# A change to a kernel

A Trainium2 kernel in raw Bass. Each change is traced through the code before it is run; then its result is given, and at the end why.

## The inputs

From the reference program:

~~~python
D_MODEL = 1024
BATCH = 1
SEQ = 256
DEPTH = 1
DEC_BATCH = 8
DEC_SEQ = 1
PAST_LEN = 1024
PAGE_SIZE = 128
ATT_HEADS = 8
ATT_HD = D_MODEL // ATT_HEADS
ATT_W = ATT_HEADS * ATT_HD
ROT_DIM = ATT_HD // 4
ROPE_THETA = 500000.0
MOBA_BLOCK = 256
MOBA_TOPK = 3
Q_BLOCK = 64
ML_HEADS = 4
ML_HD = D_MODEL // ML_HEADS
ML_W = ML_HEADS * ML_HD
ML_CHUNK = 64
EPS = 1e-6
SPLIT_SIZES = (ATT_W, ATT_W, ATT_W, ATT_W, ML_W, ML_W, ML_W, ML_W, ML_W, D_MODEL, D_MODEL, ML_HEADS, ML_HEADS)
PROJ_W = 4 * ATT_W + 5 * ML_W + 2 * D_MODEL + 2 * ML_HEADS
kernel_name = 'moba_mlstm_parallel_hybrid_step'
_drawn_inputs = setup_inputs
def setup_inputs(seed: int = 0) -> dict:
    key = jax.random.key(seed)
    ks = jax.random.split(key, 20)
    n_pages = PAST_LEN // PAGE_SIZE
    n_used = DEC_BATCH * n_pages
    n_pool = (n_used * 5) // 4
    nrm = jax.random.normal
    page_table = jax.random.permutation(ks[0], n_pool)[:n_used].reshape(DEC_BATCH, n_pages).astype(jnp.int32)
    b_gates = jnp.concatenate([0.1 * nrm(ks[1], (DEPTH, ML_HEADS)), 3.0 + 0.5 * nrm(ks[2], (DEPTH, ML_HEADS))], axis=-1)
    return {
        'x_prompt': nrm(ks[3], (BATCH, SEQ, D_MODEL), jnp.float32),
        'x_sample': nrm(ks[4], (DEC_BATCH, DEC_SEQ, D_MODEL), jnp.float32),
        'cache_k': nrm(ks[5], (DEPTH, n_pool, PAGE_SIZE, ATT_HEADS, ATT_HD), jnp.float32),
        'cache_v': nrm(ks[6], (DEPTH, n_pool, PAGE_SIZE, ATT_HEADS, ATT_HD), jnp.float32),
        'page_table': page_table,
        'state_mlstm_C': 0.05 * nrm(ks[7], (DEPTH, DEC_BATCH, ML_HEADS, ML_HD, ML_HD), jnp.float32),
        'state_mlstm_n': 0.1 * nrm(ks[8], (DEPTH, DEC_BATCH, ML_HEADS, ML_HD), jnp.float32),
        'state_mlstm_m': 0.5 * nrm(ks[9], (DEPTH, DEC_BATCH, ML_HEADS), jnp.float32),
        'norm_w': 1.0 + 0.02 * nrm(ks[10], (DEPTH, D_MODEL), jnp.float32),
        'w_in': nrm(ks[11], (DEPTH, D_MODEL, PROJ_W), jnp.float32) * D_MODEL ** -0.5,
        'b_gates': b_gates,
        'q_norm_w': 1.0 + 0.02 * nrm(ks[12], (DEPTH, ATT_HD), jnp.float32),
        'k_norm_w': 1.0 + 0.02 * nrm(ks[13], (DEPTH, ATT_HD), jnp.float32),
        'mh_norm_w': 1.0 + 0.02 * nrm(ks[14], (DEPTH, ML_HD), jnp.float32),
        'w_proj_attn': nrm(ks[15], (DEPTH, ATT_W, D_MODEL), jnp.float32) * ATT_W ** -0.5,
        'w_proj_mlstm': nrm(ks[16], (DEPTH, ML_W, D_MODEL), jnp.float32) * ML_W ** -0.5,
        'w_out': nrm(ks[17], (DEPTH, D_MODEL, D_MODEL), jnp.float32) * D_MODEL ** -0.5,
    }
def setup_inputs(seed=0):
    import zlib
    import numpy as np
    out = dict(_drawn_inputs(seed))
    spreads = {}
    factors = {'cache_k': 3.907,
     'cache_v': 3.163,
     'q_norm_w': 8.0,
     'k_norm_w': 7.568,
     'mh_norm_w': 23.896}
    for name, (base, spread) in spreads.items():
        noise = np.random.default_rng([zlib.crc32(name.encode()), seed]).standard_normal(out[name].shape)
        drawn = base * np.exp(spread * noise) if base else spread * noise
        out[name] = __import__('jax').numpy.asarray(drawn.astype(out[name].dtype))
    for name, factor in factors.items():
        out[name] = (out[name] * factor).astype(out[name].dtype)
    return out
~~~

## The kernel

This version passes the check below. Parts that the changes do not touch are left out, as marked.

~~~python
from contextlib import ExitStack
import numpy as np
import concourse.bass as bass
from concourse import mybir
F32 = mybir.dt.float32
F32R = mybir.dt.float32r
I32 = mybir.dt.int32
ALU = mybir.AluOpType
ACT = mybir.ActivationFunctionType
AX = mybir.AxisListType
ds = bass.ds
P = 128
LO = 32
D = 1024
SEQ = 256
NB = 8
T = SEQ + NB
KC = D // P
HEADS = 8
HD = 128
MH = 4
MHD = 256
EC = MHD // P
PAST = 1024
PAGE = 128
PAGES = PAST // PAGE
BLOCK = 256
PPB = BLOCK // PAGE
NBLK = PAST // BLOCK
TOPK = 3
ROT = HD // 4
THETA = 500000.0
EPS = 1e-6
SCALE = HD ** -0.5
BIG = 1e30
AQ, AK, AV, AZ, MQ, MK, MV, MO, MZ, GA, GM, GATES = (D * i for i in range(12))
GROUPS = [AK, MQ, MK, MV, AV, MO, AZ, MZ]
CHUNKS = 2 * len(GROUPS)
WRAW = 3
WSPLIT = 4
AHEAD = 3
LOW = AHEAD - 1
KSLOTS = 4
VSLOTS = 6
CSLOTS = NB
JOBS = 4
BLANKS = 6
C_ID, C_ONE, C_EPS, C_PICK, C_PICKB, C_FIRST = 0, 128, 256, 257, 273, 288
C_BACK, C_MASK, C_TRIT, C_COS, C_SIN, C_RANK, C_END = (
    288, 416, 800, 928, 928 + T, 928 + 2 * T, 928 + 2 * T + 32)
GW = LO + MH
VG = 4
VW = D // VG
VC = 32
BODY = JOBS * CHUNKS
LAST = BODY + 5 * KC
START, PERIOD = 2, 9
SUMS, SELECT, SHIFT, EXP, VALUES, TOTAL, GATHER, COLUMNS, OUT = 9, 10, 11, 12, 13, 15, 20, 21, 22
def due(g, lag):
    b, left = divmod(g - START - lag, PERIOD)
    return b if left == 0 and 0 <= b < NB else None
def key_page(g):
    b, pg = divmod(g - START, PERIOD)
    return b * PAGES + pg if 0 <= b < NB and pg < PAGES else None
def value_pair(g):
    for p in range(PAGES // 2):
        b = due(g, VALUES + 2 * p)
        if b is not None:
            return b, p
    return None
class Chain:
    def __init__(self, eng, sem):
        self.eng, self.sem, self.n = eng, sem, 0
    def link(self, ins):
        self.n += 1
        ins.then_inc(self.sem, 1)
        self.eng.wait_ge(self.sem, self.n)
    def step(self, ins):
        self.n += 1
        ins.then_inc(self.sem, 1)
    def join(self):
        self.eng.wait_ge(self.sem, self.n)
def build(nc, a, o):
    ctx = ExitStack()
    with ctx:
        def sb(name, shape, dt=F32):
            return ctx.enter_context(nc.sbuf_tensor(name, shape, dt))
        def sem(name):
            return ctx.enter_context(nc.semaphore(name))
# ... lines 90 to 98 left out
        qT = sb("qT", [P, HEADS, T])
# ... lines 100 to 114 left out
        kT = sb("kT", [P, 2, T])
        sga = nc.alloc_sbuf_tensor_at("sga", [P, KC, T], F32, offset=sga_at)
        sgm_at = nc.sbuf_base
        rs = sb("rs", [P, 2, T])
# ... lines 119 to 129 left out
        hT = sb("hT", [P, 2, T])
# ... lines 131 to 153 left out
        mstate = sb("mstate", [NB, MH])
        msnew = sb("msnew", [NB, MH])
        gexp = sb("gexp", [NB, 3 * MH, NB])
        bcg = sb("bcg", [P, 3, MH, NB])
        nT = sb("nT", [P, MH, EC, NB])
        qmask = sb("qmask", [P, EC, NB * VC])
        qprod = sb("qprod", [P, 2, EC, NB])
        kc = sb("kc", [P, EC, NB])
        sst = sb("sst", [P, 5, NB])
        svt = sb("svt", [P, EC, NB])
        qcs = sb("qcs", [P, MHD])
        ssx = sb("ssx", [P, 3, 4])
        nm = sb("nm", [P, 2, 2])
        rsum = sb("rsum", [P, 2, 2])
        mrs = sb("mrs", [P, T])
        swapped = sb("swapped", [2 * LO, 2, T])
        pj = [ctx.enter_context(nc.psum_tensor(f"pj{i}", [P, 512], F32)) for i in range(2)]
        wk = [ctx.enter_context(nc.psum_tensor(f"wk{i}", [P, 512], F32)) for i in range(4)]
        pa = [ctx.enter_context(nc.psum_tensor(f"pa{i}", [P, 512], F32)) for i in range(2)]
        pv, small = pa
        page_sums = [small[:, 64 * i:64 * (i + 1)] for i in range(2)]
        acc_out = [small[:, 128 + HEADS * i:128 + HEADS * (i + 1)] for i in range(2)]
        state_out = wk[3][:, SEQ:SEQ + EC * NB]
        ident = cst[:, C_ID:C_ID + P]
        ones = cst[:, C_ONE:C_ONE + P]
        back = cst[:, C_BACK:C_BACK + P]
        mask3 = cst[:, C_MASK:C_MASK + 384]
        triT = cst[:, C_TRIT:C_TRIT + P]
        cos = cst[:, C_COS:C_COS + T]
        sin = cst[:, C_SIN:C_SIN + T]
        room = cst[:, C_RANK:C_RANK + 32].rearrange("p (n h) -> p n h", n=NBLK)
        normw, qkw, mhw = cols[:, 0:KC], cols[:, KC:KC + 2], cols[:, KC + 2:KC + 2 + EC]
        epsc = cst[:, C_EPS:C_EPS + 1]
        pick = cst[:, C_PICK:C_PICK + 2 * HEADS].rearrange("p (c h) -> p c h", c=2)
# ... lines 188 to 213 left out
        q_spread, row_spread = sem("q_spread"), sem("row_spread")
        wload = [sem(f"wload{i}") for i in range(WRAW)]
        whi_ready, wlo_ready = sem("whi_ready"), sem("wlo_ready")
        kload = [sem(f"kload{i}") for i in range(KSLOTS)]
        vload = [sem(f"vload{i}") for i in range(VSLOTS)]
        cload = [sem(f"cload{i}") for i in range(CSLOTS // 2)]
        cstore = [sem(f"cstore{i}") for i in range(CSLOTS // 2)]
        k_used, v_used = sem("k_used"), sem("v_used")
        dve_step, act_step = sem("dve_step"), sem("act_step")
        gate_ps, gate_raw, gate_e, gate_ln = sem("gate_ps"), sem("gate_raw"), sem("gate_e"), sem("gate_ln")
        lf_ready, rows_ready, gtr_ps, wN_in, wN_ready, gexp_ready, bcg_ps = (
            sem("lf_ready"), sem("rows_ready"), sem("gtr_ps"), sem("wN_in"), sem("wN_ready"), sem("gexp_ready"), sem("bcg_ps"))
        xss_ps, xrs, qs_ps, q_ready, qs_ready, boot_done = (
            sem("xss_ps"), sem("xrs"), sem("qs_ps"), sem("q_ready"), sem("qs_ready"), sem("boot_done"))
        xhi_ready, xlo_ready = sem("xhi_ready"), sem("xlo_ready")
        swap_ready, swap_read = sem("swap_ready"), sem("swap_read")
        proj, norm_ps, mktr_ps, st_ps, mvtr_ps, g_ps, avtr_ps, den_ps, num_ps = (
            sem(n) for n in "proj norm_ps mktr_ps st_ps mvtr_ps g_ps avtr_ps den_ps num_ps".split())
        qc_ps, vbc_ps, cn_ps, l_ps, pv_ps, sc_ps, acct_ps, ptr_ps, pvh_ps, hst_ps, mln_ps = (
            sem(n) for n in "qc_ps vbc_ps cn_ps l_ps pv_ps sc_ps acct_ps ptr_ps pvh_ps hst_ps mln_ps".split())
        evac, rs_ready, w_ready, fade_ready, prob_ready, cn_ready, att_exp, sig_ready, pT_ready, sqh_ready, mrs_ready = (
            sem(n) for n in "evac rs_ready w_ready fade_ready prob_ready cn_ready att_exp sig_ready pT_ready sqh_ready mrs_ready".split())
        kT_ready, mk_ready, wl_ready, mv_ready, qm_ready, sw_ready, vnat_ready, g_read, mx_ready = (
            sem(n) for n in "kT_ready mk_ready wl_ready mv_ready qm_ready sw_ready vnat_ready g_read mx_ready".split())
        va_ready, h_ready, pm_ready, c_ready, l_read, accr_ready, smax_ready, acc_ready, p_ready, qc_read, hs_ready, attg_ready, hst_read, hmo_ready, mlg_ready, nso_ready, silu_ready = (
            sem(n) for n in "va_ready h_ready pm_ready c_ready l_read accr_ready smax_ready acc_ready p_ready qc_read hs_ready attg_ready hst_read hmo_ready mlg_ready nso_ready silu_ready".split())
        mvlo_ready, rsum_ready = sem("mvlo_ready"), sem("rsum_ready")
        table_load, gmax_ready = sem("table_load"), sem("gmax_ready")
        st_k, st_v, st_c, st_n, st_ns, st_misc, st_y = (sem(n) for n in "st_k st_v st_c st_n st_ns st_misc st_y".split())
        ep_ps, ep_act, ep_dve, ep_y, xres_load, ywk = sem("ep_ps"), sem("ep_act"), sem("ep_dve"), sem("ep_y"), sem("xres_load"), sem("ywk")
        sg_ready, a2_hi, a2_lo, mrg_hi, mrg_lo = sem("sg_ready"), sem("a2_hi"), sem("a2_lo"), sem("mrg_hi"), sem("mrg_lo")
        q_dram = nc.dram_tensor("q_dram", (NB, D), F32, kind="Internal").ap()
        rows_dram = nc.dram_tensor("rows_dram", (MH, 2 * SEQ), F32, kind="Internal").ap()
        block = ctx.enter_context(nc.Block())
        @block.sync
        def _(sp):
            def load_w(n):
                if n >= WRAW:
                    sp.wait_ge(wlo_ready, 2 * (n - WRAW + 1))
                sp.dma_start(wraw[:, n % WRAW].rearrange("p k c -> p (k c)"), a["weights"][n]).then_inc(wload[n % WRAW], 16)
            def load_states(j, h):
                if j:
                    sp.wait_ge(cstore[h], 16 * j)
                sp.dma_start(cslot[:, 2 * h:2 * h + 2].rearrange("p b c e -> p (b c e)"),
                             a["states"][j, :, 2 * h * EC * MHD:2 * (h + 1) * EC * MHD]).then_inc(cload[h], 16)
            def load_queries(n):
                load_w(n)
            for part in (0, 2):
                sp.dma_start(xT[:, 2 * part:2 * part + 2, :].rearrange("p k t -> p (k t)"),
                             a["tokens"][:, 2 * part * T:2 * (part + 1) * T]).then_inc(boot_x[part], 16)
            sp.dma_start(cst[:, 0:C_FIRST], a["consts"][:, 0:C_FIRST]).then_inc(boot_c, 16)
            sp.dma_start(cols[:, :], a["columns"]).then_inc(boot, 16)
# ... lines 266 to 298 left out
        def _(pool):
# ... lines 300 to 310 left out
            def page(cache, tile, s, used):
                phys = pool.value_load(ptab[0:1, ds(s, 1)], min_val=0, max_val=cache.shape[1] - 1)
                pool.wait_ge(used, s + 1)
                src = cache[0, ds(phys, 1)].rearrange("o t h d -> t (o h d)")
                return pool.dma_start(tile, src)
            def keys(s):
                page(a["cache_k"], kpages[:, s % KSLOTS, :], s, k_used).then_inc(kload[s % KSLOTS], 16)
            def values(s):
                page(a["cache_v"], vpages[:, s % VSLOTS, :], s, v_used).then_inc(vload[s % VSLOTS], 16)
            def queries(b):
                if b >= 2:
                    pool.wait_ge(k_used, KSLOTS + PAGES * (b - 1))
                pool.dma_start(qbc[0:1, b % 2, :], q_dram[b:b + 1, :]).then_inc(q_row[b % 2], 16)
            def spread_queries(b):
                pool.wait_ge(q_row[b % 2], 16 * ((b + 1) // 2))
                nc.gpsimd.partition_broadcast(qbc[:, b % 2, :], qbc[0:1, b % 2, :]).then_inc(q_spread, 1)
            def decay_rows(j):
                if j:
                    pool.wait_ge(n_ps, j)
                    pool.wait_ge(va_ready, j)
                    pool.wait_ge(h_ready, j)
                pool.dma_start(wt[0:1, 0:SEQ], rows_dram[j:j + 1, 0:SEQ]).then_inc(row_load, 16)
                pool.dma_start(emt[0:1, :], rows_dram[j:j + 1, SEQ:2 * SEQ]).then_inc(row_load, 16)
            def spread_rows(j):
                pool.wait_ge(row_load, 32 * (j + 1))
                nc.gpsimd.partition_broadcast(wt[:, 0:SEQ], wt[0:1, 0:SEQ]).then_inc(row_spread, 1)
                nc.gpsimd.partition_broadcast(emt, emt[0:1, :]).then_inc(row_spread, 1)
# ... lines 338 to 354 left out
            for g in range(LAST):
                b = due(g, SELECT)
                if b is not None:
                    pool.wait_ge(mx_ready, b + 1)
                    nc.gpsimd.partition_all_reduce(gm[:, b % 2, :], mx[:, b % 2, :], P, bass.bass_isa.ReduceOp.max).then_inc(gmax_ready, 1)
                s = key_page(g)
                if s is not None:
# ... lines 362 to 377 left out
        def _(pe):
            mm = nc.tensor.matmul
            def tr(out, in_, rows_):
                return nc.tensor.transpose(out, in_, ident[0:rows_, 0:rows_])
# ... lines 382 to 425 left out
            def norm_sums(ss, i):
                mm(ss[:, 0:T], ones, sq[:, i, :], start=True, stop=True).then_inc(norm_ps, 1)
# ... lines 428 to 438 left out
            def query_rows(bank, first):
                for h in range(first, first + 4):
                    last = mm(bank[0:NB, (h - first) * P:(h - first + 1) * P], qT[:, h, SEQ:T], back, start=True, stop=True)
                last.then_inc(qs_ps, 1)
            def keys_side(j, i):
                if i in (1, 3):
                    n = i // 2
                    pe.wait_ge(evac, HEADS + j * CHUNKS + n + 1)
                    if n == 0:
                        pe.wait_ge(c_ready, NB * j - 2) if j else pe.wait_ge(q_ready, HEADS)
                    else:
                        pe.wait_ge(c_ready, NB * j) if j else pe.wait_ge(qs_ready, 2)
                    norm_sums(wk[2 * n], n)
                if i in (4, 6):
                    n = i // 2 - 2
                    pe.wait_ge(kT_ready, 2 * j + n + 1)
                    mm(wk[n][:, 0:P], qT[:, 2 * j + n, 0:P], kT[:, n, 0:P], start=True, stop=True)
                    mm(wk[n][:, P:384], qT[:, 2 * j + n, P:SEQ], kT[:, n, 0:SEQ], start=True, stop=True).then_inc(sc_ps, 1)
                if i in (8, 10):
                    n = i // 2 - 4
# ... lines 459 to 480 left out
            def states_side(j, i):
                if i == 6:
                    pe.wait_ge(evac, HEADS + j * CHUNKS + 6)
                    pe.wait_ge(kT_ready, 2 * j + 2)
                    for t in range(2):
                        for n in range(2):
# ... lines 487 to 598 left out
            def beside(g):
                if g == 0:
                    pe.wait_ge(q_ready, HEADS)
                    query_rows(pa[1], 0)
                    query_rows(wk[2], 4)
# ... lines 604 to 624 left out
            def sample_tokens():
                pe.wait_ge(ep_dve, 1)
                mm(wk[0][:, 0:64], ones, epi[:, 0, :], start=True, stop=True).then_inc(ep_ps, 1)
# ... lines 628 to 647 left out
        def _(act):
            A = nc.scalar.activation
            ch = Chain(act, act_step)
            act.sem_inc(mrs_ready, 1)
            for part in (1, 3):
                act.dma_start(xT[:, 2 * part:2 * part + 2, :].rearrange("p k t -> p (k t)"),
                              a["tokens"][:, 2 * part * T:2 * (part + 1) * T]).then_inc(boot_x[part], 16)
            nc.scalar.preload_act_table_set("natural_log_exp_and_others")
            for half in range(2):
                act.wait_ge(boot_x[2 * half], 16)
                part = slice(4 * half, 4 * half + 2)
                A(xsq[:, part], xT[:, part], ACT.Square).then_inc(xsq_act, 1)
            act.wait_ge(boot_c, 16)
            act.wait_ge(xss_ps, 1)
            ch.link(A(rs[:, 0, :], wk[0][:, 0:T], ACT.Ln, scale=1.0 / D, bias=epsc))
            A(rs[:, 0, :], rs[:, 0, :], ACT.Exp, scale=-0.5).then_inc(xrs, 1)
            def split_hi(n):
                pair = n // 2
                act.wait_ge(wload[pair % WRAW], 16 * (pair // WRAW + 1))
                if n >= WSPLIT:
                    act.wait_ge(proj, n + 1 - WSPLIT)
                A(w2[:, n % WSPLIT, 0], wraw[:, pair % WRAW, :, (n % 2) * P:(n % 2 + 1) * P], ACT.Copy).then_inc(whi_ready, 1)
            split_hi(0)
            for p in range(KC // 2):
                act.wait_ge(xn_ready, 2 * p + 2)
                A(xn2[:, 0, 2 * p:2 * p + 2, :], xT[:, 2 * p:2 * p + 2, :], ACT.Copy).then_inc(xhi_ready, 1)
            split_hi(1)
            act.wait_ge(gate_ps, 1)
            for g in range(2):
                A(gr[:, g, :], pa[0][g * LO:g * LO + MH, 0:T], ACT.Identity, bias=bg[g * LO:g * LO + MH, :]).then_inc(gate_raw, 1)
            split_hi(2)
            def head_copy(n, dst, w, i, turn):
                act.wait_ge(proj, n + 1)
                ch.step(A(dst, pj[n % 2][:, 0:T], ACT.Copy, scale=w))
                A(sq[:, i, :], pj[n % 2][:, 0:T], ACT.Square).then_inc(evac, 1)
                ch.join()
                act.wait_ge(swap_read, max(0, turn - 1))
                A(swapped[0:LO, i, :], dst[LO:2 * LO], ACT.Copy)
                A(swapped[LO:2 * LO, i, :], dst[0:LO], ACT.Copy).then_inc(swap_ready, 1)
            def inv_rms(ss, dst, width):
                ch.link(A(dst, ss, ACT.Ln, scale=1.0 / width, bias=epsc))
                return A(dst, dst, ACT.Exp, scale=-0.5)
            for h in range(HEADS + 1):
                if h == 0:
                    act.wait_ge(boot, 16)
                    head_copy(h, qT[:, h, :], qkw[:, 0:1], h % 2, h)
                    split_hi(h + AHEAD)
                    act.wait_ge(gate_e, 1)
                    ch.link(A(gr[:, 3, :], gr[:, 3, :], ACT.Exp))
                    A(gr[:, 3, :], gr[:, 3, :], ACT.Ln, bias=1.0).then_inc(gate_ln, 1)
                elif h < HEADS:
                    split_hi(h + AHEAD)
                    if h >= 2:
                        act.wait_ge(norm_ps, h - 1)
                    head_copy(h, qT[:, h, :], qkw[:, 0:1], h % 2, h)
                if h >= 1:
                    g = h - 1
                    act.wait_ge(norm_ps, g + 1)
                    if g >= 2:
                        act.wait_ge(q_ready, g - 1)
                    inv_rms(wk[2 * (g % 2)][:, 0:T], rs[:, g % 2, :], HD).then_inc(rs_ready, 1)
            def fade_states(j, pair):
                act.wait_ge(qc_ps, j + 1)
                for b in (2 * pair, 2 * pair + 1):
                    A(cslot[:, b], cslot[:, b], ACT.Copy, scale=bcg[:, 0, j, b:b + 1]).then_inc(fade_ready, 1)
            def store_states(j, h):
                act.wait_ge(c_ready, NB * j + 2 * h + 2)
                act.dma_start(o["C_s"][j, :, 2 * h * EC * MHD:2 * (h + 1) * EC * MHD],
                              cslot[:, 2 * h:2 * h + 2].rearrange("p b c e -> p (b c e)")).then_inc(cstore[h], 16)
            def cache_probs(b):
                act.wait_ge(pm_ready, b + 1)
                A(probs[:, b % 2], probs[:, b % 2], ACT.Exp, scale=SCALE).then_inc(prob_ready, 1)
            def gather(b):
                act.wait_ge(v_used, VSLOTS + PAGES * (b + 1))
                act.wait_ge(acct_ps, b)
                A(accr[:, :], pv[:, 0:VW], ACT.Copy).then_inc(accr_ready, 1)
            def output_gate(j):
                act.wait_ge(evac, HEADS + (j + 1) * CHUNKS)
                A(zsig[:, 1], zraw[:, 1], ACT.Sigmoid).then_inc(sig_ready, 1)
                act.wait_ge(mln_ps, j + 1)
                act.wait_ge(mlg_ready, j)
                inv_rms(wk[3][:, 0:T], mrs[:, :], MHD).then_inc(mrs_ready, 1)
            for g in range(BODY):
# ... lines 731 to 735 left out
                if i in (2, 4):
                    n2 = i // 2 - 1
                    act.wait_ge(kT_ready, 2 * j)
                    act.wait_ge(norm_ps, HEADS + 2 * j + n2 + 1)
                    inv_rms(wk[2 * n2][:, 0:T], rs[:, n2, :], HD).then_inc(rs_ready, 1)
                if i in (8, 10):
                    n2 = i // 2 - 4
                    act.wait_ge(rsum_ready, 2 * j + n2 + 1)
                    A(att[:, n2, 0:P], att[:, n2, 0:P], ACT.Copy, scale=rsum[:, n2, 0:1])
                    A(att[:, n2, P:384], att[:, n2, P:384], ACT.Copy, scale=rsum[:, n2, 1:2]).then_inc(p_ready, 1)
                if i in (6, 8):
                    n2 = i // 2 - 3
# ... lines 748 to 754 left out
                if i == 7:
                    act.wait_ge(mktr_ps, j + 1)
                    A(mk_nat[:, :, :].rearrange("p t c -> p (t c)"), wk[2][:, :], ACT.Copy).then_inc(mk_ready, 1)
                if i == 9:
                    act.wait_ge(mvtr_ps, 2 * j + 1)
                    A(mv_nat[:, :, :].rearrange("p t c -> p (t c)"), wk[2][:, :], ACT.Copy).then_inc(mv_ready, 1)
                if i == 10:
                    act.wait_ge(mv_ready, 2 * j + 1)
# ... lines 763 to 768 left out
                    A(mvs, wk[3][0:NB, 0:MHD], ACT.Copy)
                    A(mvs2[0:NB, :], wk[3][0:NB, 0:MHD], ACT.Copy).then_inc(mv_ready, 1)
                    act.wait_ge(st_n, 16 * j)
                    A(nnew[:, :], wk[3][0:1, MHD:2 * MHD], ACT.Copy).then_inc(n_ready, 1)
                if i in (9, 11):
                    n2 = (i - 9) // 2
                    act.wait_ge(ptr_ps, 2 * j + n2 + 1)
                    A(pT[:, n2, :], wk[0][:, 0:384], ACT.Copy).then_inc(pT_ready, 1)
                if i == 11:
                    fade_states(j, 0)
                    act.wait_ge(avtr_ps, j + 1)
                    act.wait_ge(st_v, 16 * j)
                    A(v_nat[:, :, :].rearrange("p t c -> p (t c)"), wk[2][:, :], ACT.Copy).then_inc(vnat_ready, 1)
                if i == 12:
                    act.wait_ge(evac, n)
                    A(zraw[:, 2], zraw[:, 2], ACT.Sigmoid).then_inc(sig_ready, 1)
                    fade_states(j, 1)
                    act.wait_ge(cn_ps, j + 1)
                    A(cnew[:, :, :].rearrange("p c e -> p (c e)"), wk[2][:, :], ACT.Copy).then_inc(cn_ready, 1)
                if i in (13, 15):
                    fade_states(j, 2 if i == 13 else 3)
                if i == 14:
                    act.wait_ge(hmo_ready, j + 1)
                    A(sq[:, :, :], hT[:, :, :], ACT.Square).then_inc(sqh_ready, 1)
                    act.wait_ge(evac, n)
                    A(zsig[:, 0], zraw[:, 0], ACT.Sigmoid).then_inc(sig_ready, 1)
                b = due(g, EXP)
                if b is not None:
                    cache_probs(b)
                b = due(g, GATHER)
                if b is not None:
                    gather(b)
                if i < 2:
                    act.wait_ge(st_k, 16 * j)
                    act.wait_ge(mln_ps, j)
                    head_copy(n, kT[:, i, :], qkw[:, 1:2], i, HEADS + 2 * j + i)
                else:
                    dst = (mqT, mkT, rawT, vT)[i // 2 - 1][:, i % 2, :] if i < 10 else zraw[:, (2, 0, 1)[i // 2 - 5], i % 2, :]
                    act.wait_ge(proj, n + 1)
                    A(dst, pj[n % 2][:, 0:T], ACT.Copy, scale=MHD ** -0.5 if i // 2 == 2 else 1.0).then_inc(evac, 1)
                split_hi(n + AHEAD)
                if i == 1:
                    act.wait_ge(wl_ready, j + 1)
                    u = [uT[:, t, j:j + 1] for t in range(2)]
                    A(emt, emt, ACT.Exp)
                    A(wt[:, 0:SEQ], wt[:, 0:SEQ], ACT.Exp, bias=u[0])
                    A(wt[:, SEQ:384], wt[:, SEQ:384], ACT.Exp, bias=u[1]).then_inc(w_ready, 1)
                if i == 0 and j:
                    output_gate(j - 1)
                if g == 1:
                    act.dma_start(o["m_p"], gr[:, 4, SEQ - 1:SEQ]).then_inc(st_misc, 16)
                    act.dma_start(o["m_s"][0], msnew[:, :]).then_inc(st_misc, 16)
                if i == 6:
                    act.wait_ge(kT_ready, 2 * j + 2)
                    act.dma_start(o["k_p"][j], kT[:, :, 0:SEQ]).then_inc(st_k, 16)
                if i == 12:
                    act.wait_ge(vnat_ready, j + 1)
# ... lines 826 to 838 left out
            for i in range(5 * KC):
# ... lines 840 to 854 left out
                if i in (3, 5):
# ... lines 856 to 858 left out
                    part = slice(0, 4) if i == 3 else slice(4, 8)
                    A(mlg2[:, 0, part], mlg[:, part, :], ACT.Copy).then_inc(a2_hi, 1)
                if i == 5:
                    act.wait_ge(ep_dve, 1)
# ... lines 863 to 867 left out
                if i == 14:
                    act.wait_ge(ep_dve, 3)
                    A(epi[:, 4:6, :], epi[:, 4:6, :], ACT.Exp, scale=SCALE).then_inc(ep_act, 1)
                if i in (16, 17):
                    act.wait_ge(proj, HEADS + BODY + 2 * KC)
                    part = slice(0, 4) if i == 16 else slice(4, 8)
                    A(att2[:, 0, part, 0:SEQ], qT[:, part, 0:SEQ], ACT.Copy).then_inc(a2_hi, 1)
                if m < 2:
                    act.wait_ge(proj, n + 1)
                    A((sga, sgm)[m][:, c, :], banks[i % 4][:, 0:T], ACT.Sigmoid).then_inc(sg_ready, 1)
                elif m == 3:
                    act.wait_ge(ywk, KC + c + 1)
                    A(mrg2[:, 0, c, :], sgm[:, c, :], ACT.Copy).then_inc(mrg_hi, 1)
        @block.vector
        def _(dve):
            V = nc.vector
            ch = Chain(dve, dve_step)
            def split_lo(n):
                dve.wait_ge(whi_ready, n + 1)
                q, slot, half = n % WSPLIT, (n // 2) % WRAW, n % 2
                V.tensor_tensor(w2[:, q, 1], wraw[:, slot, :, half * P:(half + 1) * P], w2[:, q, 0], ALU.subtract).then_inc(wlo_ready, 1)
            dve.sem_inc(v_used, VSLOTS)
            for half in range(2):
                dve.wait_ge(boot_x[2 * half + 1], 16)
                part = slice(4 * half + 2, 4 * half + 4)
                ch.link(V.tensor_tensor(xsq[:, part], xT[:, part], xT[:, part], ALU.mult))
                dve.wait_ge(xsq_act, half + 1)
                V.tensor_tensor(xsq[:, part], xsq[:, part], xsq[:, 4 * half:4 * half + 2], ALU.add).then_inc(xsq_dve, 1)
            dve.wait_ge(boot, 16)
            dve.wait_ge(xrs, 1)
            dve.sem_inc(k_used, KSLOTS)
            def x_lo(p):
                dve.wait_ge(xhi_ready, p + 1)
                V.tensor_tensor(xn2[:, 1, 2 * p:2 * p + 2, :], xT[:, 2 * p:2 * p + 2, :], xn2[:, 0, 2 * p:2 * p + 2, :],
                                ALU.subtract).then_inc(xlo_ready, 2)
            for k in range(KC):
                V.scalar_tensor_tensor(out=xT[:, k, :], in0=xT[:, k, :], scalar=normw[:, k:k + 1], in1=rs[:, 0, :],
                                       op0=ALU.mult, op1=ALU.mult).then_inc(xn_ready, 1)
            split_lo(0)
            dve.wait_ge(xn_ready, KC)
            for p in range(KC // 2):
                x_lo(p)
            dve.wait_ge(blank, 6)
            ch.step(V.memset(gpad[:, NBLK:, :], 3.0e38))
            ch.step(V.memset(pairs[:, :, 0:NBLK - 1, :], 0.0))
            dve.wait_ge(gate_raw, 2)
            V.scalar_tensor_tensor(out=gr[:, 3, :], in0=gr[:, 1, :], scalar=-1.0, in1=gr[:, 1, :], op0=ALU.mult, op1=ALU.min).then_inc(gate_e, 1)
            for n in range(1, AHEAD):
                split_lo(n)
            def rope_norm(x, r, i, done, turn):
                part = slice(0, 2 * LO)
                dve.wait_ge(swap_ready, turn + 1)
                V.tensor_tensor(hT[part, 0, :], swapped[:, i, :], sin[part], ALU.mult).then_inc(swap_read, 1)
                ch.link(V.tensor_tensor(x[part], x[part], cos[part], ALU.mult))
                dve.wait_ge(swap_read, turn + 1)
                ch.link(V.tensor_tensor(x[part], x[part], hT[part, 0, :], ALU.add))
                V.tensor_tensor(x, x, r, ALU.mult).then_inc(done, 1)
            for h in range(HEADS):
                if h + AHEAD < HEADS + LOW:
                    split_lo(h + AHEAD)
                if h == 1:
                    dve.wait_ge(gate_ln, 1)
                    ch.link(V.tensor_scalar(gr[:, 1, :], gr[:, 1, :], 0.0, None, ALU.min))
                    ch.link(V.tensor_tensor(gr[:, 1, :], gr[:, 1, :], gr[:, 3, :], ALU.subtract))
                    ch.link(V.tensor_tensor_scan(gr[:, 3, 0:SEQ], ones[0:MH, 0:1].broadcast_to([MH, SEQ]), gr[:, 1, 0:SEQ], 0.0, ALU.mult, ALU.add))
                if h == 2:
                    ch.link(V.tensor_tensor(gr[:, 2, 0:SEQ], gr[:, 0, 0:SEQ], gr[:, 3, 0:SEQ], ALU.subtract))
                    ch.link(V.tensor_tensor_scan(gr[:, 5, 0:SEQ], ones[0:MH, 0:1].broadcast_to([MH, SEQ]), gr[:, 2, 0:SEQ], 0.0, ALU.mult, ALU.max))
                    ch.link(V.tensor_tensor(gr[:, 4, 0:SEQ], gr[:, 3, 0:SEQ], gr[:, 5, 0:SEQ], ALU.add))
                if h == 3:
                    ch.step(V.tensor_scalar(rows[:, 0, :], gr[:, 5, 0:SEQ], -1.0, None, ALU.mult))
                    ch.link(V.tensor_scalar(rows[:, 1, :], gr[:, 4, 0:SEQ], -1.0, None, ALU.mult))
                    dve.sem_inc(rows_ready, 1)
                dve.wait_ge(boot_r, 16)
                dve.wait_ge(rs_ready, h + 1)
                rope_norm(qT[:, h, :], rs[:, h % 2, :], h % 2, q_ready, h)
                dve.wait_ge(q_ready, h + 1)
            ch.step(V.tensor_copy(qTs[:, :, :], qT[:, :, SEQ:T]))
            def opening(g):
                if g == 0:
                    dve.wait_ge(row_put, 16)
                    for half in range(2):
                        dve.wait_ge(qs_ps, half + 1)
                        V.tensor_copy(qs[:, half * 512:(half + 1) * 512], (pa[1], wk[2])[half][0:NB, :]).then_inc(qs_ready, 1)
                    dve.wait_ge(gtr_ps, 1)
                    ch.step(V.tensor_copy(uT[:, :, :], pa[0][:, 0:2 * MH]))
                    ch.link(V.tensor_copy(gN[:, 0:2, :], pa[0][0:NB, 2 * MH:4 * MH]))
                    dve.wait_ge(boot_n, 32)
                    ch.link(V.tensor_tensor(gN[:, 2, :], gN[:, 1, :], mstate[:, :], ALU.add))
                    ch.link(V.tensor_tensor(msnew[:, :], gN[:, 2, :], gN[:, 0, :], ALU.max))
                    ch.step(V.tensor_tensor(gN[:, 3, :], gN[:, 2, :], msnew[:, :], ALU.subtract))
                    ch.step(V.tensor_tensor(gN[:, 4, :], gN[:, 0, :], msnew[:, :], ALU.subtract))
                    V.tensor_scalar(gN[:, 5, :], msnew[:, :], -1.0, None, ALU.mult).then_inc(wN_in, 1)
                if g == 2:
                    dve.wait_ge(wN_ready, 1)
                    V.tensor_tensor(gexp[:, :, :], wN[:, :, :].rearrange("p g h -> p (g h)").unsqueeze(2).broadcast_to([NB, 12, NB]),
                                    ident[0:NB, 0:NB].unsqueeze(1).broadcast_to([NB, 12, NB]), ALU.mult).then_inc(gexp_ready, 1)
                if g == 6:
                    dve.wait_ge(bcg_ps, 1)
                    ch.link(V.tensor_copy(bcg[:, :, :, :], pa[0][:, 64:160]))
                    dve.sem_inc(boot_done, 1)
            def score_page(s):
                b, pg = s // PAGES, s % PAGES
                if pg == 0:
                    dve.wait_ge(q_spread, b + 1)
                dve.wait_ge(kload[s % KSLOTS], 16 * (s // KSLOTS + 1))
                for h in range(HEADS):
                    k = kpages[:, s % KSLOTS, h * HD:(h + 1) * HD]
                    last = V.tensor_tensor_reduce(k, k, qbc[:, b % 2, h * HD:(h + 1) * HD], 1.0, 0.0, ALU.mult, ALU.add,
                                                  sco[:, b % 2, pg, h:h + 1])
                last.then_inc(k_used, 1)
            def select(b):
                odd = b % 2
                g4 = gpad[:, 0:NBLK]
                dve.wait_ge(g_ps, b + 1)
                V.tensor_reduce(g4, page_sums[odd].rearrange("p (n q h) -> p n h q", n=NBLK, q=PPB), AX.X, ALU.add).then_inc(g_read, 1)
                dve.wait_ge(g_read, b + 1)
                ch.link(V.tensor_tensor(wins, g4.unsqueeze(1).broadcast_to([P, NBLK - 1, NBLK, HEADS]), others, ALU.is_ge))
# ... lines 986 to 989 left out
                ch.link(V.tensor_tensor(s4, s4, cap[:, :, :].unsqueeze(2).broadcast_to([P, NBLK, PPB, HEADS]), ALU.min))
                V.tensor_reduce(mx[:, odd, :], sco[:, odd].rearrange("p a h -> p h a"), AX.X, ALU.max).then_inc(mx_ready, 1)
            def cache_side(g):
                b = due(g, SELECT)
# ... lines 994 to 996 left out
                if b is not None:
                    dve.wait_ge(gmax_ready, b + 1)
                    if b >= 2:
                        dve.wait_ge(l_ps, b - 1)
                        dve.wait_ge(v_used, VSLOTS + PAGES * (b - 1))
                    ch.step(V.tensor_copy(gmax[:, b, :], gm[:, b % 2, :]))
                    V.tensor_tensor(probs[:, b % 2], sco[:, b % 2],
                                    gm[:, b % 2, :].unsqueeze(1).broadcast_to([P, PAGES, HEADS]), ALU.subtract).then_inc(pm_ready, 1)
                b = due(g, TOTAL + 1)
                if b is not None:
                    dve.wait_ge(l_ps, b + 1)
                    V.tensor_reduce(lsum[:, b, :], page_sums[b % 2].rearrange("p (a h) -> p h a", a=PAGES), AX.X, ALU.add).then_inc(l_read, 1)
                b = due(g, OUT)
                if b is not None:
                    dve.wait_ge(acct_ps, b + 1)
                    V.tensor_copy(accS[:, b, :], acc_out[b % 2]).then_inc(acc_ready, 1)
            def keys_side(j, i):
                if i in (2, 4):
                    n = i // 2 - 1
                    dve.wait_ge(rs_ready, HEADS + 2 * j + n + 1)
                    dve.wait_ge(mlg_ready, j)
                    rope_norm(kT[:, n, :], rs[:, n, :], n, kT_ready, HEADS + 2 * j + n)
                    dve.wait_ge(kT_ready, 2 * j + n + 1)
                    if n == 1:
                        ch.step(V.tensor_copy(kTs[:, 2 * j:2 * j + 2, :], kT[:, :, SEQ:T]))
                if i in (5, 7):
                    n = i // 2 - 2
                    dve.wait_ge(sc_ps, 2 * j + n + 1)
                    dve.wait_ge(ptr_ps, 2 * j)
                    ch.step(V.tensor_tensor_reduce(att[:, n, 0:P], wk[n][:, 0:P], mask3[:, 0:P], 1.0, -3.0e38, ALU.add, ALU.max, nm[:, n, 0:1]))
                    ch.link(V.tensor_tensor_reduce(att[:, n, P:384], wk[n][:, P:384], mask3[:, P:384], 1.0, -3.0e38, ALU.add, ALU.max, nm[:, n, 1:2]))
                    V.tensor_scalar(nm[:, n, :], nm[:, n, :], -SCALE, None, ALU.mult).then_inc(smax_ready, 1)
                if i in (7, 9):
                    n = i // 2 - 3
                    dve.wait_ge(att_exp, 2 * j + n + 1)
                    V.reciprocal(rsum[:, n, :], rsum[:, n, :]).then_inc(rsum_ready, 1)
                if i == 10:
# ... lines 1034 to 1044 left out
            def new_states(j, bs):
                for b in bs:
                    dve.wait_ge(fade_ready, NB * j + b + 1)
                    dve.wait_ge(vbc_ps, 4 * j + b // 2 + 1)
                    row = (wk[0], wk[3], wk[0], wk[2])[b // 2][:, b % 2 * MHD:(b % 2 + 1) * MHD]
                    for d in range(EC):
                        last = V.scalar_tensor_tensor(out=cslot[:, b, d, :], in0=row, scalar=kc[:, d, b:b + 1], in1=cslot[:, b, d, :],
                                                      op0=ALU.mult, op1=ALU.add)
                    last.then_inc(c_ready, 1)
            def states_side(j, i):
                if i == 0:
                    dve.wait_ge(row_spread, 2 * (j + 1))
                    ch.step(V.tensor_tensor(wt[:, 0:P], wt[:, 0:P], triT, ALU.add))
                    V.tensor_tensor(wt[:, SEQ:384], wt[:, P:SEQ], triT, ALU.add).then_inc(wl_ready, 1)
                if i == 6:
                    dve.wait_ge(evac, HEADS + j * CHUNKS + 6)
# ... lines 1061 to 1066 left out
                    ch.link(V.tensor_tensor(nT[:, j, :, :], nT[:, j, :, :], bcg[:, 0, j, :].unsqueeze(1).broadcast_to([P, EC, NB]), ALU.mult))
                    V.tensor_tensor(nT[:, j, :, :], nT[:, j, :, :], kc[:, :, :], ALU.add).then_inc(nso_ready, 1)
                if i == 8:
                    dve.wait_ge(st_ps, j + 1)
# ... lines 1071 to 1086 left out
                if i == 10:
                    dve.wait_ge(mv_ready, 2 * j + 2)
                    V.tensor_tensor(mvs2[LO:LO + NB, :], mvs, mvs2[0:NB, :], ALU.subtract).then_inc(mvlo_ready, 1)
                if i == 11:
                    dve.wait_ge(den_ps, j + 1)
# ... lines 1092 to 1108 left out
                if i == 13:
                    dve.wait_ge(sig_ready, 3 * j + 1)
                    ch.join()
                    V.tensor_tensor(hT[:, :, :], hT[:, :, :], zraw[:, 2], ALU.mult).then_inc(hmo_ready, 1)
                if i == 15:
                    new_states(j, (4, 5))
            def round_end(j):
                new_states(j, (6, 7))
            def round_close(j):
                dve.wait_ge(sig_ready, 3 * j + 3)
                ch.step(V.tensor_tensor(zraw[:, 1], zraw[:, 1], zsig[:, 1], ALU.mult))
                dve.wait_ge(mrs_ready, j + 2)
                dve.wait_ge(hmo_ready, j + 1)
                for e in range(EC):
                    ch.step(V.scalar_tensor_tensor(out=hT[:, e, :], in0=hT[:, e, :], scalar=mhw[:, e:e + 1], in1=mrs[:, :],
                                                   op0=ALU.mult, op1=ALU.mult))
                ch.join()
                V.tensor_tensor(mlg[:, 2 * j:2 * j + 2, :], hT[:, :, :], zraw[:, 1], ALU.mult).then_inc(mlg_ready, 1)
            for g in range(BODY):
                j, i = g // CHUNKS, g % CHUNKS
# ... lines 1129 to 1142 left out
            E = [epi[:, i, :].rearrange("p (h b) -> p h b", h=HEADS) for i in range(8)]
            hb = "p b h -> p h b"
            def token_scores():
                dve.wait_ge(ep_ps, 1)
                ch.link(V.tensor_copy(E[1], wk[0][:, 0:64].rearrange("p (h b) -> p h b", h=HEADS)))
                ch.link(V.tensor_tensor(E[2], E[1], gmax[:, :, :].rearrange(hb), ALU.max))
                ch.step(V.tensor_tensor(E[4], gmax[:, :, :].rearrange(hb), E[2], ALU.subtract))
                ch.link(V.tensor_tensor(E[5], E[1], E[2], ALU.subtract))
                dve.sem_inc(ep_dve, 2)
            def merged_samples():
                dve.wait_ge(ep_act, 1)
                ch.link(V.tensor_tensor(E[6], lsum[:, :, :].rearrange(hb), E[4], ALU.mult))
                ch.link(V.tensor_tensor(E[6], E[6], E[5], ALU.add))
                ch.step(V.tensor_tensor(E[3], vTs[:, :, :], E[5], ALU.mult))
                ch.link(V.reciprocal(E[6], E[6]))
            def merged_values():
                dve.wait_ge(acc_ready, NB)
                ch.link(V.tensor_tensor(E[7], accS[:, :, :].rearrange(hb), E[4], ALU.mult))
                ch.link(V.tensor_tensor(E[7], E[7], E[3], ALU.add))
                ch.link(V.tensor_tensor(E[7], E[7], E[6], ALU.mult))
                ch.link(V.tensor_tensor(qT[:, :, SEQ:T], qT[:, :, SEQ:T], E[7], ALU.mult))
                ch.link(V.tensor_copy(att2[:, 0, :, SEQ:T], qT[:, :, SEQ:T]))
                V.tensor_tensor(att2[:, 1, :, SEQ:T], qT[:, :, SEQ:T], att2[:, 0, :, SEQ:T], ALU.subtract).then_inc(a2_lo, 1)
            banks = [pj[0], pj[1], wk[1], wk[2]]
            for i in range(5 * KC + 1):
# ... lines 1168 to 1187 left out
                if i in (4, 6):
                    part = slice(0, 4) if i == 4 else slice(4, 8)
                    dve.wait_ge(a2_hi, i // 2 - 1)
                    V.tensor_tensor(mlg2[:, 1, part], mlg[:, part, :], mlg2[:, 0, part], ALU.subtract).then_inc(a2_lo, 1)
                if i in (17, 18):
                    part = slice(0, 4) if i == 17 else slice(4, 8)
                    dve.wait_ge(a2_hi, i - 14)
                    V.tensor_tensor(att2[:, 1, part, 0:SEQ], qT[:, part, 0:SEQ], att2[:, 0, part, 0:SEQ], ALU.subtract).then_inc(a2_lo, 1)
                if m == 2:
                    dve.wait_ge(proj, HEADS + BODY + i + 1)
                    dve.wait_ge(sg_ready, KC + c + 1)
                    V.tensor_tensor(sgm[:, c, :], banks[i % 4][:, 0:T], sgm[:, c, :], ALU.mult).then_inc(ywk, 1)
                elif m == 3:
                    dve.wait_ge(proj, HEADS + BODY + i + 1)
                    ch.link(V.tensor_tensor(sga[:, c, :], banks[i % 4][:, 0:T], sga[:, c, :], ALU.mult))
                    V.tensor_tensor(sgm[:, c, :], sga[:, c, :], sgm[:, c, :], ALU.add).then_inc(ywk, 1)
                if i == 21:
                    merged_samples()
                if i > 4 * KC:
                    c = i - 4 * KC - 1
                    dve.wait_ge(proj, HEADS + BODY + i)
                    if c == 0:
                        dve.wait_ge(xres_load, 16)
                    V.tensor_tensor(yout[:, c, :], banks[(i - 1) % 4][:, 0:T], xres[:, c, :], ALU.add).then_inc(ep_y, 1)
def two_sided(x):
    out = np.zeros((x.shape[0], GW), np.float32)
    out[:, 0:MH], out[:, LO:GW] = x[:, 0:MH], x[:, MH:2 * MH]
    return out
ORDER = np.concatenate([np.arange(ROT // 2), np.arange(ROT, ROT + LO - ROT // 2), np.arange(ROT // 2, ROT),
                        np.arange(ROT + LO - ROT // 2, HD)])
def constants():
    c = np.zeros((P, C_END), np.float32)
    c[:, C_ID:C_ID + P] = np.eye(P)
    c[:, C_ONE:C_ONE + P] = 1.0
    half = ROT // 2
    c[np.arange(P), C_BACK + ORDER] = 1.0
    r = np.arange(P)
    later = np.where(r[None, :] <= r[:, None], 0.0, -BIG)
    c[:, C_MASK:C_MASK + P] = later
    c[:, C_MASK + SEQ:C_MASK + 384] = later
    c[:, C_TRIT:C_TRIT + P] = later.T
    pos = np.concatenate([np.arange(SEQ), np.full(NB, PAST)]).astype(np.float32)
    inv = (THETA ** (-(np.arange(half, dtype=np.float64) * 2.0) / ROT)).astype(np.float32)
    ang = (inv[:, None] * pos[None, :]).astype(np.float64)
    c[:, C_COS:C_COS + T] = 1.0
    for s in range(2):
        c[s * LO:s * LO + half, C_COS:C_COS + T] = np.cos(ang)
        c[s * LO:s * LO + half, C_SIN:C_SIN + T] = np.sin(ang) * (2 * s - 1)
    c[:, C_RANK:C_RANK + 32] = 2 * BIG * (TOPK - 0.5 - np.repeat(np.arange(NBLK)[::-1], HEADS))[None, :]
    c[:, C_EPS] = EPS
    for b in range(NB):
        c[VC * (b % VG) + b // VG, C_PICKB + b] = 1.0
    for h in range(HEADS):
        c[VC * (h // 2) + h % 2, C_PICK + HEADS * (h % 2) + h] = 1.0
    return c
_INS = ["cache_k", "cache_v", "page_table", "state_mlstm_m"]
_OUTS = [("y", (P, KC * T)), ("k_p", (JOBS, P, 2, SEQ)), ("v_p", (JOBS, P, 2 * 256)),
         ("C_p", (MH, P, EC * MHD)), ("n_p", (1, 1, MH, MHD)), ("m_p", (MH, 1)),
         ("k_s", (P, HEADS * NB)), ("v_s", (P, HEADS * NB)),
         ("C_s", (MH, P, NB * EC * MHD)), ("n_s", (P, MH * EC * NB)), ("m_s", (1, NB, MH))]
def weight_pairs(w_in, w_proj_mlstm, w_proj_attn, w_out):
    pair = np.concatenate([ORDER, HD + ORDER])
    cuts = [w_in[:, AQ + 256 * n + pair] for n in range(4)]
    cuts += [w_in[:, g + 256 * j + (pair if g == AK else np.arange(256))] for j in range(JOBS) for g in GROUPS]
    for w in (w_in[:, GA:GA + D], w_in[:, GM:GM + D], w_proj_mlstm, w_proj_attn, w_out):
        cuts += [w[:, 256 * n:256 * (n + 1)] for n in range(4)]
    return np.stack([c.reshape(KC, P, 256).transpose(1, 0, 2).reshape(P, KC * 256) for c in cuts])
def kernel(**inputs):
# ... lines 1256 to 1259 left out
    for name in _INS:
        x = np.ascontiguousarray(inputs[name])
        arrays[f"in_{name}"] = x
        a[name] = nc.dram_tensor(f"in_{name}", x.shape, mybir.dt.from_np(x.dtype), kind="ExternalInput").ap()
    def cols(name):
        return np.ascontiguousarray(inputs[name]).reshape(-1, P).T
    w_in = np.ascontiguousarray(inputs["w_in"])[0]
    C = np.ascontiguousarray(inputs["state_mlstm_C"])[0].reshape(NB, MH, EC, P, MHD)
# ... lines 1268 to 1278 left out
    for name, x in laid_out.items():
        x = np.ascontiguousarray(x)
        arrays[f"in_{name}"] = x
        a[name] = nc.dram_tensor(f"in_{name}", x.shape, F32, kind="ExternalInput").ap()
    for name, shape in _OUTS:
        o[name] = nc.dram_tensor(f"out_{name}", shape, F32, kind="ExternalOutput").ap()
# ... lines 1285 to 1299 left out
~~~

## The check

Each version is built for the chip and then run in the instruction-level simulator with its race detector on. The run must end, and the outputs must be finite and agree with the reference within bounds. A version can fail by a data race, a semaphore race, a deadlock, NaN or inf, wrong values, a read of memory that it has not written, or a refusal by the build. The simulator fills memory that was never written with NaN and refuses most reads of bytes that still belong to an earlier tile.

## Change 1, to the kernel above

~~~diff
--- before.py
+++ after.py
@@ -166,7 +166,6 @@
         nm = sb("nm", [P, 2, 2])
         rsum = sb("rsum", [P, 2, 2])
         mrs = sb("mrs", [P, T])
-        swapped = sb("swapped", [2 * LO, 2, T])
         pj = [ctx.enter_context(nc.psum_tensor(f"pj{i}", [P, 512], F32)) for i in range(2)]
         wk = [ctx.enter_context(nc.psum_tensor(f"wk{i}", [P, 512], F32)) for i in range(4)]
         pa = [ctx.enter_context(nc.psum_tensor(f"pa{i}", [P, 512], F32)) for i in range(2)]
@@ -226,7 +225,6 @@
         xss_ps, xrs, qs_ps, q_ready, qs_ready, boot_done = (
             sem("xss_ps"), sem("xrs"), sem("qs_ps"), sem("q_ready"), sem("qs_ready"), sem("boot_done"))
         xhi_ready, xlo_ready = sem("xhi_ready"), sem("xlo_ready")
-        swap_ready, swap_read = sem("swap_ready"), sem("swap_read")
         proj, norm_ps, mktr_ps, st_ps, mvtr_ps, g_ps, avtr_ps, den_ps, num_ps = (
             sem(n) for n in "proj norm_ps mktr_ps st_ps mvtr_ps g_ps avtr_ps den_ps num_ps".split())
         qc_ps, vbc_ps, cn_ps, l_ps, pv_ps, sc_ps, acct_ps, ptr_ps, pvh_ps, hst_ps, mln_ps = (
@@ -676,21 +674,17 @@
             for g in range(2):
                 A(gr[:, g, :], pa[0][g * LO:g * LO + MH, 0:T], ACT.Identity, bias=bg[g * LO:g * LO + MH, :]).then_inc(gate_raw, 1)
             split_hi(2)
-            def head_copy(n, dst, w, i, turn):
+            def head_copy(n, dst, w, i):
                 act.wait_ge(proj, n + 1)
-                ch.step(A(dst, pj[n % 2][:, 0:T], ACT.Copy, scale=w))
+                A(dst, pj[n % 2][:, 0:T], ACT.Copy, scale=w)
                 A(sq[:, i, :], pj[n % 2][:, 0:T], ACT.Square).then_inc(evac, 1)
-                ch.join()
-                act.wait_ge(swap_read, max(0, turn - 1))
-                A(swapped[0:LO, i, :], dst[LO:2 * LO], ACT.Copy)
-                A(swapped[LO:2 * LO, i, :], dst[0:LO], ACT.Copy).then_inc(swap_ready, 1)
             def inv_rms(ss, dst, width):
                 ch.link(A(dst, ss, ACT.Ln, scale=1.0 / width, bias=epsc))
                 return A(dst, dst, ACT.Exp, scale=-0.5)
             for h in range(HEADS + 1):
                 if h == 0:
                     act.wait_ge(boot, 16)
-                    head_copy(h, qT[:, h, :], qkw[:, 0:1], h % 2, h)
+                    head_copy(h, qT[:, h, :], qkw[:, 0:1], h % 2)
                     split_hi(h + AHEAD)
                     act.wait_ge(gate_e, 1)
                     ch.link(A(gr[:, 3, :], gr[:, 3, :], ACT.Exp))
@@ -699,7 +693,7 @@
                     split_hi(h + AHEAD)
                     if h >= 2:
                         act.wait_ge(norm_ps, h - 1)
-                    head_copy(h, qT[:, h, :], qkw[:, 0:1], h % 2, h)
+                    head_copy(h, qT[:, h, :], qkw[:, 0:1], h % 2)
                 if h >= 1:
                     g = h - 1
                     act.wait_ge(norm_ps, g + 1)
@@ -801,7 +795,7 @@
                 if i < 2:
                     act.wait_ge(st_k, 16 * j)
                     act.wait_ge(mln_ps, j)
-                    head_copy(n, kT[:, i, :], qkw[:, 1:2], i, HEADS + 2 * j + i)
+                    head_copy(n, kT[:, i, :], qkw[:, 1:2], i)
                 else:
                     dst = (mqT, mkT, rawT, vT)[i // 2 - 1][:, i % 2, :] if i < 10 else zraw[:, (2, 0, 1)[i // 2 - 5], i % 2, :]
                     act.wait_ge(proj, n + 1)
@@ -914,13 +908,12 @@
             V.scalar_tensor_tensor(out=gr[:, 3, :], in0=gr[:, 1, :], scalar=-1.0, in1=gr[:, 1, :], op0=ALU.mult, op1=ALU.min).then_inc(gate_e, 1)
             for n in range(1, AHEAD):
                 split_lo(n)
-            def rope_norm(x, r, i, done, turn):
-                part = slice(0, 2 * LO)
-                dve.wait_ge(swap_ready, turn + 1)
-                V.tensor_tensor(hT[part, 0, :], swapped[:, i, :], sin[part], ALU.mult).then_inc(swap_read, 1)
-                ch.link(V.tensor_tensor(x[part], x[part], cos[part], ALU.mult))
-                dve.wait_ge(swap_read, turn + 1)
-                ch.link(V.tensor_tensor(x[part], x[part], hT[part, 0, :], ALU.add))
+            def rope_norm(x, r, done):
+                low, high, both = slice(0, LO), slice(LO, 2 * LO), slice(0, 2 * LO)
+                ch.step(V.tensor_tensor(hT[low, 0, :], x[high], sin[high], ALU.mult))
+                ch.step(V.tensor_tensor(hT[high, 0, :], x[low], sin[low], ALU.mult))
+                ch.link(V.tensor_tensor(x[both], x[both], cos[both], ALU.mult))
+                ch.link(V.tensor_tensor(x[both], x[both], hT[both, 0, :], ALU.add))
                 V.tensor_tensor(x, x, r, ALU.mult).then_inc(done, 1)
             for h in range(HEADS):
                 if h + AHEAD < HEADS + LOW:
@@ -940,7 +933,7 @@
                     dve.sem_inc(rows_ready, 1)
                 dve.wait_ge(boot_r, 16)
                 dve.wait_ge(rs_ready, h + 1)
-                rope_norm(qT[:, h, :], rs[:, h % 2, :], h % 2, q_ready, h)
+                rope_norm(qT[:, h, :], rs[:, h % 2, :], q_ready)
                 dve.wait_ge(q_ready, h + 1)
             ch.step(V.tensor_copy(qTs[:, :, :], qT[:, :, SEQ:T]))
             def opening(g):
@@ -1015,7 +1008,7 @@
                     n = i // 2 - 1
                     dve.wait_ge(rs_ready, HEADS + 2 * j + n + 1)
                     dve.wait_ge(mlg_ready, j)
-                    rope_norm(kT[:, n, :], rs[:, n, :], n, kT_ready, HEADS + 2 * j + n)
+                    rope_norm(kT[:, n, :], rs[:, n, :], kT_ready)
                     dve.wait_ge(kT_ready, 2 * j + n + 1)
                     if n == 1:
                         ch.step(V.tensor_copy(kTs[:, 2 * j:2 * j + 2, :], kT[:, :, SEQ:T]))
@@ -1232,7 +1225,7 @@
     c[:, C_COS:C_COS + T] = 1.0
     for s in range(2):
         c[s * LO:s * LO + half, C_COS:C_COS + T] = np.cos(ang)
-        c[s * LO:s * LO + half, C_SIN:C_SIN + T] = np.sin(ang) * (2 * s - 1)
+        c[s * LO:s * LO + half, C_SIN:C_SIN + T] = np.sin(ang) * (1 - 2 * s)
     c[:, C_RANK:C_RANK + 32] = 2 * BIG * (TOPK - 0.5 - np.repeat(np.arange(NBLK)[::-1], HEADS))[None, :]
     c[:, C_EPS] = EPS
     for b in range(NB):
~~~

### Trace

1. Hunks in order.
   - `swapped` (SBUF, [64, 2, T], the last SBUF tensor before the PSUM ones) goes away.
   - Semaphores `swap_ready` and `swap_read` go away.
   - `head_copy` loses `turn`. The copy into `dst` loses `ch.step`, the join goes, and so do the `swap_read` wait and the two cross-partition ACT copies.
   - Three calls of `head_copy` (heads 0, 1 to 7, and the keys) drop the last argument.
   - `rope_norm` loses `i` and `turn`. Two DVE products read `x[high]` and `x[low]` directly and write `hT[low]` and `hT[high]`; `x*cos`, the add and `x*r` stay.
   - The two `rope_norm` calls change to match.
   - The sine table's sign becomes `(1 - 2 * s)`.

2. Signs. Before, `hT[0:32] = x[32:64] * sin[0:32]` with factor 2*0-1 = -1, and `hT[32:64] = x[0:32] * sin[32:64]` with factor +1. Now `hT[low] = x[high] * sin[high]`. For s=1 the factor is 1-2 = -1, so low gets x_low*cos - x_high*sin. `hT[high] = x[low] * sin[low]`, where s=0 gives +1, so high gets x_high*cos + x_low*sin. Both halves match the old result. The angle rows are the same in both halves, since `ang` is written to rows 0..15 and 32..47.

3. Padding rows. Rows 16..31 and 48..63 of `sin` are zero from `np.zeros`, and the cosine rows there are 1.0. For row 16, `hT` = x[48]*0 = 0 and x stays x*1. These rows pass through unchanged, as before. `x` is finite there, because ACT copied all 128 partitions from `pj`.

4. Operand legality. First product: in0 `x[32:64]`, in1 `sin[32:64]`, output `hT[0:32]`, each [32, 264]. Do two SBUF inputs start in different quadrants, which the Trainium skill's Vector engine page ties to a refusal and a possible hang? Both start at 32. In the second product both start at 0 and the output is at 32. The page compares only the inputs for that refusal; an output in another quadrant than the last output merely holds the instruction. The printed line `mvs2[LO:LO + NB, :]` from `mvs` and `mvs2[0:NB, :]` also shifts its output from 0 to 32. The new operands have legal starts and equal shapes.

5. Does DVE see ACT's write of `x` without `swap_ready`? The remaining wait is `rs_ready`, h+1. Take h=0. ACT issues `A(dst...)`, then Square with `evac`. In iteration h=1, after `head_copy(1)`, it waits `norm_ps` 1, runs a linked Ln, then Exp with `rs_ready`. The norm depends on PE reading `sq`, written by the Square behind the copy. ScalarE is strict FIFO by the PSUM page, and the `rs_ready` increment sits on an engine instruction after the copy. Head 4: `rs_ready` 5 comes from g=4 in iteration 5, after `head_copy(4)`. Head 7: `rs_ready` 8 comes in iteration 8, where only `inv_rms` runs. Every value follows its own copy.

6. Keys. Round j=0, n=0: the copy is at i=0; the rs for n=0 is produced at i=2 with total 9, and DVE waits 8+0+0+1 = 9. For n=1, the copy is at i=1, rs is at i=4 with total 10, and the wait is 10. For j=3, n=1, the wait is 8+6+2 = 16, from the sixteenth increment. The copy always precedes it on ACT.

7. Is anything else protected by the removed `swap_read` wait? It stood after `dst` and `sq` were written, so in that call it guarded only `swapped`. `sq` reuse in the opening rests on `norm_ps` h-1, and in rounds on `mln_ps` j. `rs` reuse rests on `q_ready` g-1, or, after round j=0, on `kT_ready` 2j. `kT` overwrites rest on `st_k` and `mln_ps`. None used the swap pair.

8. ACT chain count. Dropping `ch.step` lowers both `self.n` and the semaphore's increments together. The next `ch.link` for Ln waits its own number. The `evac` increment is on the Square, after the copy that also reads `pj`, so PE may refill the bank only after both. The removed join ordered the copy for ACT's reading of `dst`, and those reads are gone too.

9. DVE hazards inside `rope_norm`. Let n be the count on entry. Product one gives n+1, product two n+2, `x*cos` n+3 with a wait for n+3. The add then reads `hT` and `x` after all three have completed, so both read-after-write pairs are closed. The add is linked as n+4, so `x*r` is closed as well.

10. Could `x[both] * cos` overwrite `x` while the products still read it? There is no wait between product two and the in-place multiply. This is write-after-read on one engine. The Vector page says the next op does not start until the pipe empties after its last input is consumed, and the PSUM page calls VectorE strict FIFO. Its stale-data warning concerns a reader after a writer, not this direction. In addition, product two writes quadrant 1 and the multiply writes quadrant 0, so by the page's model the multiply is held until earlier Vector work finishes. Whether a detector ignores same-engine write-after-read is not spelled out there; the FIFO order is the only support for it.

11. `hT` reuse. At h=1 the first product overwrites `hT[low]`, whose last reader was head 0's add, linked before. In rounds, `mlg_ready` j precedes `rope_norm`, and `mlg` is computed after the `hT` readers: DVE, plus ACT's Square through `sqh_ready`, `mln_ps` and `mrs_ready`. The byte range, partitions 0..63 of plane 0, is as before. `hT[low]` and `hT[high]` do not overlap each other.

12. Progress and space. Only waits were removed, together with all their printed increments, so no new cycle arises. SBUF use shrinks by 2*264*4 = 2112 bytes per partition; no printed SBUF allocation follows `swapped`. Parts of `keys_side` and `states_side` are left out, but the printed `swap` users are all removed. The sine rows load with the constants covered by `boot_r` before head 0, as before.

13. Weighing. Arithmetic, input quadrants, ACT-to-DVE ordering and the chain values all hold. The riskiest new access is DVE's direct read of `x[high]` and `x[low]` of ACT's copy, closed by `dve.wait_ge(rs_ready, h + 1)` and its key counterpart. Second is the in-place cosine multiply right behind those reads, closed by Vector issue order. The forecast is a pass.

Verdict before the run: it passes the check (chance of passing: 91 in 100).

### Result

The version failed with a data race.

~~~text
RaceCondition: Single-core race (core 0)
WRITE(qT) without proper synchronization with prior op READ(qT) which is DVE instruction #24, but this WRITE is only synchronized with DVE instructions through #21.
Prior Instruction I-7366 : DVE TensorTensor wait:S[rs_ready]>=1 out=[dt.float32@hT_set:[[528, 32], [1, 264]]] in=[dt.float32@qT_set+67584:[[2112, 32], [1, 264]], dt.float32@cst_set+48808:[[1488, 32], [1, 264]]] op=AluOpType.mult  update:S[dve_step]++1
Current Instruction I-7368 : DVE TensorTensor out=[dt.float32@qT_set:[[2112, 64], [1, 264]]] in=[dt.float32@qT_set:[[2112, 64], [1, 264]], dt.float32@cst_set+928:[[1488, 64], [1, 264]]] op=AluOpType.mult  update:S[dve_step]++1
~~~

## Trying a fix

Step 10 weighed this write-after-read and wrongly let issue order close it. The prior READ, I-7366, is head 0's first product: `qT` offset 67584 is 32 * 2112, so `x[high]`. The current WRITE, I-7368, is the cosine multiply over partitions 0 to 63, and so overwrites that input. Both products use `ch.step`, which increments `dve_step` without a wait, so DVE is synchronized only through #21 while the read is #24. The second product reads `x[low]` under the same exposure. A repair that keeps the in-place write needs a wait or an explicit drain between both reads and that write. Linking the second product waits for the count that includes both. It sits inside `rope_norm`, so it mends the `qT` and `kT` calls together.

~~~diff
--- before.py
+++ after.py
@@ -912,5 +912,5 @@
                 low, high, both = slice(0, LO), slice(LO, 2 * LO), slice(0, 2 * LO)
                 ch.step(V.tensor_tensor(hT[low, 0, :], x[high], sin[high], ALU.mult))
-                ch.step(V.tensor_tensor(hT[high, 0, :], x[low], sin[low], ALU.mult))
+                ch.link(V.tensor_tensor(hT[high, 0, :], x[low], sin[low], ALU.mult))
                 ch.link(V.tensor_tensor(x[both], x[both], cos[both], ALU.mult))
                 ch.link(V.tensor_tensor(x[both], x[both], hT[both, 0, :], ALU.add))
~~~

With n the entry count, the link waits for `dve_step` n+2, so both products have finished before the cosine multiply writes `x`. The counts stay the same, and the waited increments come from earlier DVE instructions, so no new cycle arises. A hidden second fault could lie in an order that `swap_ready` or `swap_read` supplied, but `rs_ready` follows each ACT copy, and the first `rs` reuse for keys follows `q_ready` through `norm_ps`. A pass is likely. Chance of passing: 93 in 100.

The patched version passed the check.

The patched version passed in the simulator; it was not run on a chip. The patch cures the fault: one link waits for both products, so both `qT` and `kT` calls gain the order. It undoes nothing of the change: `swapped` and its semaphores stay out. By the model given below, a chip already holds the multiply, so there the wait adds no order; it supplies the order that the checker asks for. The printed code shows no other place to mend.

## Why change 1 failed

The rule comes from the message: a DVE write over bytes that an earlier DVE instruction reads needs a wait or an explicit drain, program order aside. Before the change the product read `swapped`, and `swap_ready` ordered ACT's reads of `x` before the multiply.

On a chip the Vector engine page's model says a held instruction starts only when every earlier one has finished. Product two's output starts in quadrant 1 and the multiply's in quadrant 0, so the multiply is held. By that model only the checker objects; a chip was not run.

The trace in hindsight. Step 10 went wrong. It picked the exact pair, then accepted "the FIFO order is the only support for it", although it had noted that the detector's treatment was open. It also quoted the drain rule without its exception, that an op which is not held starts earlier; its quadrant argument was sound by that model, for the chip alone. Step 13 repeated the closure as "Vector issue order".

The printed code showed the missing wait: `ch.step` has no `wait_ge`, and the wait in `ch.link` follows its own instruction. Removing `swapped` made `x` a source of two unawaited readers. Step 9 counted the increments correctly but applied the waits only to read-after-write pairs. The patched version keeps those counts and adds a wait ahead of the in-place write. The signs in step 2 and the 2112 bytes in step 12 hold.

To carry over. When a scratch copy is removed and its readers turn to the original, look for an in-place write that follows on the same Vector queue, and require a semaphore wait or an explicit drain between those reads and that write for this checker. A wait placed after the overwriting instruction does not order it.
